# A second Q/K layout (16 partitions per head, longer DMA rows) for some steps, with masked grams, reworked norm sums and a retuned schedule

A Trainium2 kernel in Tile, reviewed for correctness before it was run.

## The reference

~~~python
import numpy as np
def setup_inputs():
    batch, heads, seq, dim = 8, 12, 512, 64
    return {
        "Q": np.random.randn(batch, heads, seq, dim).astype(np.float32),
        "K": np.random.randn(batch, heads, seq, dim).astype(np.float32),
        "V": np.random.randn(batch, heads, seq, dim).astype(np.float32),
    }
def reference(Q: np.ndarray, K: np.ndarray, V: np.ndarray) -> np.ndarray:
    Q_norm = Q / (np.linalg.norm(Q, axis=-2, keepdims=True) + 1e-10)
    K_norm = K / (np.linalg.norm(K, axis=-2, keepdims=True) + 1e-10)
    attn = np.einsum('bhnd,bhne->bhde', Q_norm, K_norm)
    attn = np.exp(attn - np.max(attn, axis=-1, keepdims=True))
    attn = attn / (np.sum(attn, axis=-1, keepdims=True) + 1e-10)
    return np.einsum('bhnd,bhde->bhne', V, attn).astype(np.float32)
import numpy as _np_drawn
_drawn = setup_inputs
def setup_inputs():
    _np_drawn.random.seed(176970710)
    return _drawn()
~~~

## The kernel before

This version passed the check below.

~~~python
from contextlib import ExitStack
import concourse.bass as bass
import concourse.tile as tile
from concourse import bass_utils, mybir
from concourse._compat import with_exitstack
from concourse.masks import make_identity
F32 = mybir.dt.float32
BF16 = mybir.dt.bfloat16
AF = mybir.ActivationFunctionType
ALU = mybir.AluOpType
PAR = {'NB': {'qk': 7, 'v': 3, 'vb': 2, 'qm': 2, 'sq': 2, 'vt': 2, 'so': 6, 'sm': 2, 'ab': 4},
 'TAIL': 3,
 'FINE': (0,),
 'ACTQ': True,
 'X': 1.27,
 'R': {'ck': 14.3601,
       'q': -46.9145,
       'sq': -4.5261,
       'sk': 21.309,
       'gr': 31.9137,
       's1': -8.269,
       'rd': 14.1273,
       'nn': -13.565,
       'pw': -22.1669,
       'kx': 16.8281,
       'lg': -36.3133,
       'qs': 14.727,
       'ex': 7.4539,
       'nm': 23.5766,
       'cv': -5.1919,
       'vt': 13.5707,
       'vc': 31.4911,
       'ou': -17.6156,
       'oc': 6.4318},
 'BIAS': {('cv', 'DVE'): 12.3272,
          ('vc', 'ACT'): 5.2627,
          ('oc', 'DVE'): 7.9654,
          ('q0', 'ACT'): -9.0842,
          ('sk', 'ACT'): 4.174,
          ('sk', 'DVE'): 5.4091,
          ('cv', 'ACT'): 0.906,
          ('cv', 'POOL'): -0.1651,
          ('ck', 'DVE'): -11.8527,
          ('ck', 'ACT'): -10.4645,
          ('ck', 'POOL'): -15.4937,
          ('oc', 'ACT'): 4.7795,
          ('sq', 'DVE'): -12.3114,
          ('sq', 'ACT'): -21.9953,
          ('q0', 'DVE'): -28.6804,
          ('q0', 'POOL'): -29.3142,
          ('vc', 'DVE'): -20.4676},
 'QK_PACE': 0.9356,
 'V_FROM': 0.0874,
 'V_PACE': 0.7666,
 'ST_LAG': 6.0835,
 'SPLIT': 3,
 'HALF': (10, 11),
 'WAKE': ('SP',),
 'CUTS': ((0, 0, 6, 0, 124), (0, 0, 6, 124, 128), (0, 6, 16, 0, 128), (1, 0, 16, 0, 128))}
D = 64
T = 32
TT = T // 2
HU = 4
LN_EXP = 6
LO, HI = slice(0, D), slice(D, 2 * D)
class Order:
    HOP = 0.06
    SLACK = 0.05
    QUEUE = 8
    FLIGHT = 2.0
    CHUNK, FETCH, FIRST = 256, 6.1, 190
    def __init__(self, size, port):
        self.pieces = {}
        self.size = size
        self.port = port
    def add(self, key, engines, after, behind, rank, emit):
        after, behind = (tuple(a for a in x if a is not None) for x in (after, behind))
        self.pieces[key] = (engines, after, behind, rank, emit)
    def pause(self, begin, cost, n, done):
        k0, k1 = (self.count - self.FIRST) // self.CHUNK, (self.count + n - self.FIRST) // self.CHUNK
        wait = 0.0
        if k1 > k0 and k1 >= 0:
            at = begin + cost * (self.FIRST + self.CHUNK * k1 - self.count) / n
            wait = max(0.0, self.last + self.FETCH - at)
            if done:
                self.last = at + wait
        if done:
            self.count += n
        return wait
    def run(self):
        end, begun, free, landed, order = {}, {}, {}, [], []
        self.count, self.last, held = 0, -9.0, 0.0
        self.idle = 0.0
        todo = dict(self.pieces)
        while todo:
            best = []
            for key, (engines, after, behind, rank, _) in todo.items():
                if any(a not in end for a in after + behind):
                    continue
                ready = max([end[a] + self.HOP for a in after] + [begun[a] for a in behind], default=0.7)
                pick = None
                for eng, cost in engines.items():
                    begin = max(ready, free.get(eng, 0.7))
                    if eng == "DMA":
                        if len(landed) >= self.QUEUE:
                            begin = max(begin, landed[-self.QUEUE])
                        done = max(begin + self.FLIGHT, landed[-1] if landed else 0.0) + cost
                        busy = begin + 0.45
                    else:
                        cost, bias = cost if isinstance(cost, tuple) else (cost, 0.0)
                        if self.port(key, eng):
                            begin = max(begin, held)
                        if eng == "PE":
                            cost += self.pause(begin, cost, self.size(key), False)
                        done = busy = begin + cost
                        done += bias
                    if pick is None or done < pick[0]:
                        pick = (done, begin, busy, eng, done if eng == "DMA" else busy)
                best.append((pick[1], rank, key, pick))
            first = min(b[0] for b in best)
            begin, rank, key, (_, _, busy, eng, done) = min(
                (b for b in best if b[0] <= first + self.SLACK), key=lambda b: (b[1], b[0], str(b[2])))
            end[key] = done
            begun[key] = begin
            free[eng] = busy
            if eng == "DMA":
                if landed:
                    self.idle += max(0.0, begin + self.FLIGHT - landed[-1])
                landed.append(done)
            if self.port(key, eng):
                held = busy
            if eng == "PE":
                self.pause(begin, todo[key][0]["PE"], self.size(key), True)
            order.append((begin, len(order), key, eng))
            del todo[key]
        self.end = end
        self.order = sorted(order)
        return [(self.pieces[key][4], eng) for _, _, key, eng in self.order]
@with_exitstack
def kernel_body(
    ctx: ExitStack,
    tc: tile.TileContext,
    Q: bass.AP,
    K: bass.AP,
    V: bass.AP,
    out: bass.AP,
):
    nc = tc.nc
    B, H, N, _ = Q.shape
    assert N == 16 * T and Q.shape[3] == D
    S = B * H // (2 * HU)
    W = S // 2
    TAIL = PAR["TAIL"]
    FINE = PAR["FINE"]
    Qf, Kf = (x.rearrange("b h (p t) d -> (b h p) (t d)", t=TT).rearrange("(w r e p) x -> w e p r x", r=2, e=2, p=128)
              for x in (Q, K))
    Vu = V.rearrange("b h (p t) d -> (b h p) (t d)", t=T).rearrange("(w r p) x -> w r p x", r=2, p=128)
    Of = out.rearrange("b h (p j) d -> (b h p) (j d)", j=TT).rearrange("(w r e p) x -> w e p r x", r=2, e=2, p=128)
    ctx.enter_context(tc.manual_schedule())
    NB = PAR["NB"]
    edge = ctx.enter_context(tc.tile_pool(name="edge", bufs=1))
    qp = ctx.enter_context(tc.tile_pool(name="qp", bufs=NB["qk"]))
    vp = ctx.enter_context(tc.tile_pool(name="vp", bufs=NB["v"]))
    vbp = ctx.enter_context(tc.tile_pool(name="vbp", bufs=NB["vb"]))
    qmp = ctx.enter_context(tc.tile_pool(name="qmp", bufs=NB["qm"]))
    sqp = ctx.enter_context(tc.tile_pool(name="sqp", bufs=NB["sq"]))
    vtp = ctx.enter_context(tc.tile_pool(name="vtp", bufs=NB["vt"]))
    sop = ctx.enter_context(tc.tile_pool(name="sop", bufs=NB["so"]))
    abp = ctx.enter_context(tc.tile_pool(name="abp", bufs=NB["ab"]))
    const = ctx.enter_context(tc.tile_pool(name="const", bufs=1))
    small = ctx.enter_context(tc.tile_pool(name="small", bufs=NB["sm"]))
    ps_v = ctx.enter_context(tc.tile_pool(name="ps_v", bufs=1, space=bass.MemoryType.PSUM))
    ps_l = ctx.enter_context(tc.tile_pool(name="ps_l", bufs=1, space=bass.MemoryType.PSUM))
    ps_o = ctx.enter_context(tc.tile_pool(name="ps_o", bufs=2, space=bass.MemoryType.PSUM))
    grams_only = ExitStack()
    ps_g = grams_only.enter_context(tc.tile_pool(name="ps_g", bufs=1, space=bass.MemoryType.PSUM))
    late = {}
    def late_pool():
        if not late:
            grams_only.close()
            late["p"] = ctx.enter_context(tc.tile_pool(name="ps_t", bufs=4, space=bass.MemoryType.PSUM))
        return late["p"]
    qk32, qkb, sq, v32, vb, gram, st, s2, nn, r12, kqs, lg, ls, ex, ab, vps, vt, po, so = ({} for _ in range(19))
    def cols(c):
        return slice(0, T) if c is None else slice(c * TT, (c + 1) * TT)
    def copy(eng, o, i):
        if eng == "ACT":
            nc.scalar.copy(o, i)
        elif eng == "DVE":
            nc.vector.tensor_copy(o, i)
        else:
            nc.gpsimd.tensor_scalar(out=o, in0=i, scalar1=1.0, scalar2=0.0, op0=ALU.mult, op1=ALU.add)
    def load_qk(s, x, c):
        w, e = divmod(s, 2)
        if (s, x) not in qk32:
            qk32[s, x] = qp.tile([128, T, D], F32, name="qk32")
        issue = nc.scalar if (s, x) == (0, 1) and PAR["ACTQ"] else nc.sync
        o = qk32[s, x][:, cols(c)].rearrange("p t d -> p (t d)")
        i = (Qf, Kf)[x][w, e]
        if c is None:
            issue.dma_start(out=o.rearrange("p (r x) -> p r x", r=2), in_=i)
        else:
            issue.dma_start(out=o, in_=i[:, c])
    def load_v(w, r):
        v32[w, r] = vp.tile([128, T, D], F32, name="v32")
        nc.sync.dma_start(out=v32[w, r].rearrange("p t d -> p (t d)"), in_=Vu[w, r])
    def store(s, i):
        if s == S - PAR["SPLIT"]:
            for r, j0, j1, a, b in PAR["CUTS"]:
                nc.sync.dma_start(out=Of[s // 2, s % 2, a:b, r, j0 * D:j1 * D], in_=so[s][a:b, r, j0:j1].rearrange("p j d -> p (j d)"))
        elif s in PAR["HALF"]:
            for r in range(2):
                nc.sync.dma_start(out=Of[s // 2, s % 2, :, r], in_=so[s][:, r].rearrange("p j d -> p (j d)"))
        elif i is None:
            nc.sync.dma_start(out=Of[s // 2, s % 2], in_=so[s].rearrange("p r j d -> p r (j d)"))
        else:
            nc.sync.dma_start(out=Of[s // 2, s % 2, :, i], in_=so[s][:, i].rearrange("p j d -> p (j d)"))
    def heads(c):
        return slice(0, 2) if c is None else slice(c, c + 1)
    def cast_qk(eng, s, x, c):
        if (s, x) not in qkb:
            qkb[s, x] = qmp.tile([128, TT, 2, D], BF16, name="qb" if x == 0 else "kb")
        copy(eng, qkb[s, x][:, :, heads(c)], qk32[s, x][:, cols(c)].rearrange("p (r t) d -> p t r d", t=TT))
    def square(eng, s, x, c):
        if s not in sq:
            sq[s] = sqp.tile([128, 2, TT, 2, D], BF16, name="sq")
        o, i = sq[s][:, x, :, heads(c)], qkb[s, x][:, :, heads(c)]
        if eng == "ACT":
            nc.scalar.activation(o, i, AF.Square)
        else:
            nc.vector.tensor_tensor(out=o, in0=i, in1=i, op=ALU.mult)
    def grams(s):
        gram[s] = ps_g.tile([128, HU, 4, 2 * D], F32, name="gram")
        for t in range(TT):
            for h in range(HU):
                q, k = (qkb[s, x][32 * h:32 * (h + 1), t].rearrange("p r d -> p (r d)") for x in range(2))
                nc.tensor.matmul(gram[s][:, h, 0], k, q, start=(t == 0), stop=(t == TT - 1))
    def sums(s):
        st[s] = ps_l.tile([D, 4, 2 * D], F32, name="l")
        for t in range(0, TT, 4):
            for x in range(2):
                nc.tensor.matmul(st[s][32 * x:32 * (x + 1)].rearrange("p t d -> p (t d)"), hm,
                                 sq[s][:, x, t:t + 4].rearrange("p t r d -> p (t r d)"), start=(t == 0), stop=(t == TT - 4))
    def fold(s):
        s2[s] = small.tile([D, 2 * D], F32, name="s2")
        nc.vector.tensor_reduce(out=s2[s], in_=st[s].rearrange("p t d -> p d t"), axis=mybir.AxisListType.X, op=ALU.add)
    def norms(s):
        nn[s] = ps_l.tile([128, 2 * HU], F32, name="l")
        nc.tensor.matmul(nn[s], s2[s], sel, start=True, stop=True)
    def powers(s):
        ln = small.tile([128, 2 * HU], F32, name="ln")
        r12[s] = small.tile([128, 2 * HU], F32, name="r12")
        nc.scalar.activation(ln, nn[s], AF.Ln, bias=tiny[:, 0:1])
        nc.scalar.activation(r12[s], ln, AF.Exp, scale=-0.5)
    def scale_k(s):
        kqs[s] = small.tile([128, HU, 2 * D], F32, name="kqs")
        nc.vector.tensor_tensor(out=kqs[s], in0=gram[s][:, :, 0], in1=r12[s][:, HU:, None].to_broadcast([128, HU, 2 * D]), op=ALU.mult)
    def logits(s):
        for h in range(HU):
            nc.tensor.transpose(gram[s][:, h, 1], kqs[s][:, h], ident)
    def scales_q(s, r):
        if r == 0:
            ls[s] = small.tile([128, HU, D], F32, name="ls")
        half = (LO, HI)[r]
        nc.vector.tensor_tensor(out=ls[s][half], in0=gram[s][half, :, 1, half], in1=r12[s][half, :HU, None].to_broadcast([D, HU, D]), op=ALU.mult)
    def exps(s):
        ex[s] = small.tile([128, HU, D], F32, name="ex")
        nc.scalar.activation(ex[s].rearrange("p h d -> p (h d)"), ls[s].rearrange("p h d -> p (h d)"), AF.Exp)
    def normalise(s):
        z = small.tile([128, HU], F32, name="z")
        nc.vector.tensor_reduce(out=z, in_=ex[s], axis=mybir.AxisListType.X, op=ALU.add)
        ri = small.tile([128, HU], F32, name="rinv")
        nc.vector.reciprocal(ri, z)
        rb = small.tile([128, HU, 2], F32, name="rb")
        nc.vector.tensor_tensor(out=rb, in0=ri[:, :, None].to_broadcast([128, HU, 2]),
                                in1=side[:, None, :].to_broadcast([128, HU, 2]), op=ALU.mult)
        ab[s] = abp.tile([128, HU, 2, D], BF16, name="ab")
        nc.vector.tensor_tensor(out=ab[s], in0=ex[s][:, :, None, :].to_broadcast([128, HU, 2, D]),
                                in1=rb[:, :, :, None].to_broadcast([128, HU, 2, D]), op=ALU.mult)
    def cast_v(eng, w, r, c):
        if w not in vb:
            vb[w] = vbp.tile([128, TT, 2, D, 2], BF16, name="vb")
        copy(eng, vb[w][:, :, r, :, c], v32[w, r][:, cols(c)])
    def vtrans(w, q, f):
        js = range(4 * q, 4 * q + 4) if f is None else range(4 * q + 2 * f, 4 * q + 2 * f + 2)
        pool = ps_v if f is None else late_pool()
        ps = vps[w, q, f] = pool.tile([128, len(js), 128], F32, name="vps")
        for n, j in enumerate(js):
            nc.tensor.transpose(ps[:, n], vb[w][:, j].rearrange("p r d c -> p (r d c)").bitcast(F32), ident)
    def vcopy(eng, w, q, f):
        if w not in vt:
            vt[w] = vtp.tile([128, TT, 128, 2], BF16, name="vt")
        o = vt[w][:, 4 * q:4 * q + 4] if f is None else vt[w][:, 4 * q + 2 * f:4 * q + 2 * f + 2]
        copy(eng, o.rearrange("p j x c -> p (j x c)"), vps[w, q, f].rearrange("p j x -> p (j x)").bitcast(BF16))
    def outs(s, x):
        w, half = divmod(s, 2)
        po[s, x] = ps_o.tile([128, 4, 2, D], F32, name="po")
        for j in range(4):
            for h in range(HU):
                x16 = slice(16 * (4 * half + h), 16 * (4 * half + h + 1))
                v = vt[w][:, 4 * x + j, x16, :].rearrange("p x c -> p (x c)")
                nc.tensor.matmul(po[s, x][32 * h:32 * (h + 1), j].rearrange("p r d -> p (r d)"), v,
                                 ab[s][:, h].rearrange("p r d -> p (r d)"), start=True, stop=True, tile_position=(0, 32 * h))
    def ocopy(eng, s, x):
        if x == 0:
            so[s] = sop.tile([128, 2, TT, D], F32, name="so")
        copy(eng, so[s][:, :, 4 * x:4 * x + 4].rearrange("p r j d -> p j r d"), po[s, x])
    pad = edge.tile([128, 96], F32, name="pad")
    nc.gpsimd.memset(pad[:1], 0.0)
    for n, queue in enumerate(PAR["WAKE"]):
        (nc.scalar if queue == "ACT" else nc.sync).dma_start(out=pad[16 * (n + 1):16 * (n + 2), 0:16], in_=K.rearrange("b h n d -> (b h n) d")[0:16, 0:16])
    def parts(s):
        return (0, 1) if s in FINE else (None,)
    for c in parts(0):
        load_qk(0, 0, c)
        load_qk(0, 1, c)
    nc.scalar.add_instruction(mybir.InstLoadActFuncSet(
        name=nc.get_next_instruction_name(), engine=mybir.EngineType.Activation, ins=[], outs=[], act_func_set_id=LN_EXP))
    ident = const.tile([128, 128], F32, name="ident")
    make_identity(nc, ident)
    hm = const.tile([128, 32], BF16, name="hm")
    nc.gpsimd.memset(hm, 0.0)
    own = const.tile([128, HU], F32, name="own")
    nc.vector.tensor_reduce(out=own, in_=ident.rearrange("p (h i) -> p h i", h=HU), axis=mybir.AxisListType.X, op=ALU.add)
    nc.vector.tensor_copy(hm[:, 0:HU], own)
    sel = const.tile([D, 2 * HU], F32, name="sel")
    for x in range(2):
        nc.gpsimd.tensor_copy(sel[:, HU * x:HU * (x + 1)], ident[0:D, 32 * x:32 * x + HU])
    tiny = const.tile([128, 1], F32, name="tiny")
    nc.gpsimd.memset(tiny, 1e-20)
    side = const.tile([128, 2], F32, name="side")
    nc.vector.tensor_reduce(out=side, in_=ident.rearrange("p (r d) -> p r d", r=2), axis=mybir.AxisListType.X, op=ALU.add)
    def size(key):
        n = {"gr": 128, "s1": 16, "nn": 4, "lg": 8, "vt": 8, "ou": 32}[key[0]]
        return n // 2 if key[0] == "vt" and key[-1] is not None else n
    LOCK = {"ck", "q0", "sq", "sk", "nm", "cv"}
    def port(key, eng):
        return eng == "POOL" or eng == "DVE" and key[0] in LOCK
    plan = Order(size, port)
    X = PAR["X"]
    R, BIAS = PAR["R"], PAR["BIAS"]
    def v_at(v):
        return PAR["V_FROM"] + PAR["V_PACE"] * (v / W)
    CHOICE = ("ck", "q0", "sq", "sk", "cv", "vc", "oc")
    def piece(key, engines, after, behind, rank, fn, *args):
        if key[0] in CHOICE:
            engines = {e: (c, BIAS.get((key[0], e), 0.0)) for e, c in engines.items()}
            plan.add(key, engines, after, behind, rank, lambda eng: fn(eng, *args))
        else:
            plan.add(key, engines, after, behind, rank, lambda eng: fn(*args))
    def back(kind, i, n, *rest):
        return (kind, i - n, *rest) if i - n >= 0 else None
    def every(kind, s, *mid):
        return [(kind, s, *mid, c) for c in parts(s)] if s >= 0 else []
    def two(c, fixed, each):
        return fixed + each * (T if c is None else TT) * D / 1000
    def uses(i):
        s, x = divmod(i, 2)
        return every("ck" if x else "q0", s)
    last = None
    for s in range(S):
        for c in parts(s):
            for x in range(2):
                key = ("l" + "qk"[x], s, c)
                piece(key, {"DMA": 2 * X if c is None else X}, uses(2 * s + x - NB["qk"]), [last],
                      PAR["QK_PACE"] * ((s + 0.5 * (c or 0)) / S), load_qk, s, x, c)
                last = key
    SM = NB["sm"]
    for s in range(S):
        for c in parts(s):
            dve, act, tt = two(c, 0.16, 0.52), two(c, 0.18, 0.84), two(c, 0.16, 0.52)
            for x, (load, cast, sqr, rank) in enumerate((("lq", "q0", "sq", "q"), ("lk", "ck", "sk", "ck"))):
                free = [("gr", s - NB["qm"])] + every(sqr, s - NB["qm"]) if s >= NB["qm"] else []
                piece((cast, s, c), {"DVE": dve, "ACT": act, "POOL": 2 * dve}, [(load, s, c)] + free, [], R[rank] + 0.01 * s, cast_qk, s, x, c)
                piece((sqr, s, c), {"DVE": tt, "ACT": act}, [(cast, s, c), back("s1", s, NB["sq"])], [], R[sqr] + 0.01 * s, square, s, x, c)
        piece(("gr", s), {"PE": 1.2}, every("ck", s) + every("q0", s) + [back("qs", s, 1, 0), back("qs", s, 1, 1)], [], R["gr"] + 0.01 * s, grams, s)
        piece(("s1", s), {"PE": 1.2}, every("sk", s) + every("sq", s) + [back("pw", s, 1)], [], R["s1"] + 0.01 * s, sums, s)
        piece(("rd", s), {"DVE": 0.69}, [("s1", s), back("nn", s, SM)], [], R["rd"] + 0.01 * s, fold, s)
        piece(("nn", s), {"PE": 0.3}, [("rd", s)], [], R["nn"] + 0.01 * s, norms, s)
        piece(("pw", s), {"ACT": 0.52}, [("nn", s), back("qs", s, SM, 0), back("qs", s, SM, 1)], [], R["pw"] + 0.01 * s, powers, s)
        piece(("kx", s), {"DVE": 0.69}, [("gr", s), ("pw", s), back("lg", s, SM)], [], R["kx"] + 0.01 * s, scale_k, s)
        piece(("lg", s), {"PE": 0.7}, [("kx", s)], [], R["lg"] + 0.01 * s, logits, s)
        for r in range(2):
            piece(("qs", s, r), {"DVE": 0.43}, [("lg", s), back("ex", s, SM)], [("qs", s, 0)] if r else [], R["qs"] + 0.01 * s, scales_q, s, r)
        piece(("ex", s), {"ACT": 0.425}, [("qs", s, 0), ("qs", s, 1), back("nm", s, SM)], [], R["ex"] + 0.01 * s, exps, s)
        piece(("nm", s), {"DVE": 1.55}, [("ex", s)] + [back("ou", s, NB["ab"], x) for x in range(4)], [], R["nm"] + 0.01 * s, normalise, s)
    def turns(w):
        return [(q, f) for q in range(4) for f in ((0, 1) if w == W - 1 and q >= TAIL else (None,))]
    last, turned = None, None
    for w in range(W):
        for r in range(2):
            n = 2 * w + r - NB["v"]
            free = [("cv", n // 2, n % 2, h) for h in range(2)] if n >= 0 else []
            piece(("lv", w, r), {"DMA": 2 * X}, free, [last], v_at(w + 0.5 * r), load_v, w, r)
            last = ("lv", w, r)
            for c in range(2):
                free = [("vt", w - NB["vb"], *t) for t in turns(w - NB["vb"])] if w >= NB["vb"] else []
                piece(("cv", w, r, c), {"POOL": 1.4, "DVE": 0.72, "ACT": 1.34},
                      [("lv", w, r)] + free, [("cv", w, r, 0)] if c else [], R["cv"] + 0.01 * (4 * w + 2 * r + c), cast_v, w, r, c)
        for n, (q, f) in enumerate(turns(w)):
            if f is None:
                before = turns(w)[n - 1] if n else turns(w - 1)[-1] if w else None
                wait = [("vc", w if n else w - 1, *before)] if before else []
            else:
                wait = [("qs", S - 1, 0), ("qs", S - 1, 1)] + ([("vc", w, *turns(w)[n - 4])] if n >= 4 and turns(w)[n - 4][1] is not None else [])
            piece(("vt", w, q, f), {"PE": 0.5 if f is not None else 0.68}, [("cv", w, r, c) for r in range(2) for c in range(2)] + wait, [turned],
                  R["vt"] + 0.02 * w, vtrans, w, q, f)
            turned = ("vt", w, q, f)
            copies = {"ACT": 0.6, "DVE": 0.42} if f is not None else {"ACT": 1.01, "DVE": 0.69}
            free = [("ou", 2 * (w - NB["vt"]) + e, x) for e in range(2) for x in range(4)] if w >= NB["vt"] else []
            piece(("vc", w, q, f), copies, [("vt", w, q, f)] + free, [("vc", w, *turns(w)[n - 1])] if n else [], R["vc"] + 0.02 * w, vcopy, w, q, f)
    def halves(s):
        return (None,)
    for s in range(S):
        for x in range(4):
            n = 4 * s + x - 2
            wait = [("oc", n // 4, n % 4)] if n >= 0 else []
            order = [("ou", s, x - 1) if x else back("ou", s, 1, 3)]
            piece(("ou", s, x), {"PE": 0.56}, [("vc", s // 2, *t) for t in turns(s // 2) if t[0] == x] + [("nm", s)] + wait, order, R["ou"] + 0.01 * s, outs, s, x)
            free = ([("st", s - NB["so"], i) for i in halves(s - NB["so"])] if x == 0 and s >= NB["so"] else [])
            order = [("oc", s, x - 1) if x else back("oc", s, 1, 3)]
            piece(("oc", s, x), {"ACT": 0.6, "DVE": 0.69}, [("ou", s, x)] + free, order, R["oc"] + 0.01 * s, ocopy, s, x)
        last = None
        for i in halves(s):
            order = [("st", s, 0) if i else ("st", s - 1, halves(s - 1)[-1]) if s else None]
            piece(("st", s, i), {"DMA": 2 * X if i is None else X}, [("oc", s, x) for x in range(4)], order, v_at(0.5 * s) + PAR["ST_LAG"], store, s, i)
    ahead = [(k, 0, c) for c in parts(0) for k in ("lq", "lk")]
    for (emit, eng), (_, _, key, _) in zip(plan.run(), plan.order):
        if key not in ahead:
            emit(eng)
_INS = ['Q', 'K', 'V']
_OUTS = [((8, 12, 512, 64), 'float32')]
def kernel(**inputs):
    import numpy as _np
    import concourse.bacc as _bacc
    import concourse.tile as _tile
    from concourse import mybir as _mybir
    from concourse.bass_utils import run_bass_kernel_spmd as _run
    nc = _bacc.Bacc("TRN2", target_bir_lowering=False, num_devices=1)
    arrays, args = {}, []
    for name in _INS:
        a = _np.ascontiguousarray(inputs[name])
        if a.dtype.kind in "iu":
            a = a.astype(_np.int64)
        arrays[f"in_{name}_dram"] = a
        args.append(nc.dram_tensor(f"in_{name}_dram", a.shape, _mybir.dt.from_np(a.dtype), kind="ExternalInput").ap())
    for i, (shape, dtype) in enumerate(_OUTS):
        dt = _mybir.dt.from_np(_np.dtype(dtype))
        args.append(nc.dram_tensor(f"out_{i}_dram", shape, dt, kind="ExternalOutput").ap())
    with _tile.TileContext(nc) as tc:
        kernel_body(tc, *args)
    r = _run(nc, [arrays], core_ids=[0])
    got = tuple(r.results[0][f"out_{i}_dram"] for i in range(len(_OUTS)))
    return got[0]
~~~

## The change

For steps 1 to 4 the kernel loads Q and K with 16 partitions per head, so each DMA row is 8 KiB contiguous instead of two 4 KiB runs. A 32-row matmul then holds two heads, so Q is cast into two parity-masked copies and one matmul yields both heads' grams. The two diagonal blocks are scaled by the K norms, then added and transposed by one matmul with a stacked identity. The sums of squares are split per operand over four PSUM quadrants so that the square buffers halve, and the list planner's ranks and biases are retuned.

~~~diff
--- before.py
+++ after.py
@@ -12,52 +12,59 @@
  'TAIL': 3,
  'FINE': (0,),
  'ACTQ': True,
  'X': 1.27,
- 'R': {'ck': 14.3601,
-       'q': -46.9145,
-       'sq': -4.5261,
-       'sk': 21.309,
-       'gr': 31.9137,
-       's1': -8.269,
-       'rd': 14.1273,
-       'nn': -13.565,
-       'pw': -22.1669,
-       'kx': 16.8281,
-       'lg': -36.3133,
-       'qs': 14.727,
-       'ex': 7.4539,
-       'nm': 23.5766,
-       'cv': -5.1919,
-       'vt': 13.5707,
-       'vc': 31.4911,
-       'ou': -17.6156,
-       'oc': 6.4318},
- 'BIAS': {('cv', 'DVE'): 12.3272,
-          ('vc', 'ACT'): 5.2627,
-          ('oc', 'DVE'): 7.9654,
-          ('q0', 'ACT'): -9.0842,
-          ('sk', 'ACT'): 4.174,
-          ('sk', 'DVE'): 5.4091,
-          ('cv', 'ACT'): 0.906,
-          ('cv', 'POOL'): -0.1651,
-          ('ck', 'DVE'): -11.8527,
-          ('ck', 'ACT'): -10.4645,
-          ('ck', 'POOL'): -15.4937,
-          ('oc', 'ACT'): 4.7795,
-          ('sq', 'DVE'): -12.3114,
-          ('sq', 'ACT'): -21.9953,
-          ('q0', 'DVE'): -28.6804,
-          ('q0', 'POOL'): -29.3142,
-          ('vc', 'DVE'): -20.4676},
- 'QK_PACE': 0.9356,
- 'V_FROM': 0.0874,
- 'V_PACE': 0.7666,
- 'ST_LAG': 6.0835,
+ 'R': {'ck': -22.4355,
+       'q': -58.979,
+       'sq': 8.8953,
+       'sk': 87.461,
+       'gr': 115.1078,
+       's1': 72.6482,
+       'rd': 61.2414,
+       'nn': -14.167,
+       'pw': -122.7448,
+       'kx': -4.8738,
+       'lg': -47.4763,
+       'qs': -27.9749,
+       'ex': 38.4008,
+       'nm': -4.3242,
+       'cv': -20.2888,
+       'vt': 86.5781,
+       'vc': -27.908,
+       'ou': 26.3559,
+       'oc': 86.0175},
+ 'BIAS': {('cv', 'DVE'): 3.5472,
+          ('vc', 'ACT'): 33.8237,
+          ('oc', 'DVE'): 9.7574,
+          ('q0', 'ACT'): 8.6126,
+          ('sk', 'ACT'): -50.3485,
+          ('sk', 'DVE'): 76.2585,
+          ('cv', 'ACT'): 2.2132,
+          ('cv', 'POOL'): 3.0663,
+          ('ck', 'DVE'): 28.4022,
+          ('ck', 'ACT'): -2.9809,
+          ('ck', 'POOL'): -27.8906,
+          ('oc', 'ACT'): 9.3321,
+          ('sq', 'DVE'): 33.0171,
+          ('sq', 'ACT'): 32.675,
+          ('q0', 'DVE'): -43.3867,
+          ('q0', 'POOL'): -44.9347,
+          ('vc', 'DVE'): 6.6412,
+          ('q1', 'DVE'): -47.1557,
+          ('q1', 'ACT'): 31.7402,
+          ('q1', 'POOL'): -58.5001},
+ 'QK_PACE': 15.9432,
+ 'V_FROM': 1.2527,
+ 'V_PACE': 10.4878,
+ 'ST_LAG': 17.0031,
  'SPLIT': 3,
+ 'LONG': (1, 2, 3, 4),
+ 'XL': 1.2575,
  'HALF': (10, 11),
  'WAKE': ('SP',),
- 'CUTS': ((0, 0, 6, 0, 124), (0, 0, 6, 124, 128), (0, 6, 16, 0, 128), (1, 0, 16, 0, 128))}
+ 'CUTS': ((0, 0, 6, 0, 124), (0, 0, 6, 124, 128), (0, 6, 16, 0, 128), (1, 0, 16, 0, 128)),
+ 'SQ4': 1,
+ 'GL': 1.9}
 D = 64
 T = 32
 TT = T // 2
 HU = 4
@@ -150,11 +157,12 @@
     assert N == 16 * T and Q.shape[3] == D
     S = B * H // (2 * HU)
     W = S // 2
     TAIL = PAR["TAIL"]
-    FINE = PAR["FINE"]
+    FINE, LONG = PAR["FINE"], PAR["LONG"]
     Qf, Kf = (x.rearrange("b h (p t) d -> (b h p) (t d)", t=TT).rearrange("(w r e p) x -> w e p r x", r=2, e=2, p=128)
               for x in (Q, K))
+    Ql, Kl = (x.rearrange("b h (p t) d -> (b h p) (t d)", t=T).rearrange("(w r e p) x -> w e r p x", r=2, e=2, p=4 * T // 2) for x in (Q, K))
     Vu = V.rearrange("b h (p t) d -> (b h p) (t d)", t=T).rearrange("(w r p) x -> w r p x", r=2, p=128)
     Of = out.rearrange("b h (p j) d -> (b h p) (j d)", j=TT).rearrange("(w r e p) x -> w e p r x", r=2, e=2, p=128)
     ctx.enter_context(tc.manual_schedule())
     NB = PAR["NB"]
@@ -162,8 +170,9 @@
     qp = ctx.enter_context(tc.tile_pool(name="qp", bufs=NB["qk"]))
     vp = ctx.enter_context(tc.tile_pool(name="vp", bufs=NB["v"]))
     vbp = ctx.enter_context(tc.tile_pool(name="vbp", bufs=NB["vb"]))
     qmp = ctx.enter_context(tc.tile_pool(name="qmp", bufs=NB["qm"]))
+    kbp = ctx.enter_context(tc.tile_pool(name="kbp", bufs=NB["qm"]))
     sqp = ctx.enter_context(tc.tile_pool(name="sqp", bufs=NB["sq"]))
     vtp = ctx.enter_context(tc.tile_pool(name="vtp", bufs=NB["vt"]))
     sop = ctx.enter_context(tc.tile_pool(name="sop", bufs=NB["so"]))
     abp = ctx.enter_context(tc.tile_pool(name="abp", bufs=NB["ab"]))
@@ -196,9 +205,12 @@
             qk32[s, x] = qp.tile([128, T, D], F32, name="qk32")
         issue = nc.scalar if (s, x) == (0, 1) and PAR["ACTQ"] else nc.sync
         o = qk32[s, x][:, cols(c)].rearrange("p t d -> p (t d)")
         i = (Qf, Kf)[x][w, e]
-        if c is None:
+        if s in LONG:
+            for r, half in enumerate((LO, HI)):
+                issue.dma_start(out=o[half], in_=(Ql, Kl)[x][w, e, r])
+        elif c is None:
             issue.dma_start(out=o.rearrange("p (r x) -> p r x", r=2), in_=i)
         else:
             issue.dma_start(out=o, in_=i[:, c])
     def load_v(w, r):
@@ -217,51 +229,94 @@
             nc.sync.dma_start(out=Of[s // 2, s % 2, :, i], in_=so[s][:, i].rearrange("p j d -> p (j d)"))
     def heads(c):
         return slice(0, 2) if c is None else slice(c, c + 1)
     def cast_qk(eng, s, x, c):
+        if s in LONG:
+            qkb[s, x] = kbp.tile([128, T, D], BF16, name="kb")
+            copy(eng, qkb[s, x], qk32[s, x])
+            return
         if (s, x) not in qkb:
-            qkb[s, x] = qmp.tile([128, TT, 2, D], BF16, name="qb" if x == 0 else "kb")
+            if x:
+                qkb[s, x] = kbp.tile([128, T, D], BF16, name="kb").rearrange("p (t r) d -> p t r d", r=2)
+            else:
+                qkb[s, x] = qmp.tile([128, 2, T, D], BF16, name="qb")[:, 0].rearrange("p (t r) d -> p t r d", r=2)
         copy(eng, qkb[s, x][:, :, heads(c)], qk32[s, x][:, cols(c)].rearrange("p (r t) d -> p t r d", t=TT))
+    def mask_q(eng, s, r):
+        if (s, 0) not in qkb:
+            qkb[s, 0] = qmp.tile([128, 2, T, D], BF16, name="qb")
+        o, i, m = qkb[s, 0][:, r], qk32[s, 0], par[:, r:r + 1]
+        if eng == "ACT":
+            nc.scalar.activation(o, i, AF.Copy, scale=m)
+        else:
+            (nc.vector if eng == "DVE" else nc.gpsimd).tensor_scalar(out=o, in0=i, scalar1=m, scalar2=0.0, op0=ALU.mult, op1=ALU.add)
     def square(eng, s, x, c):
-        if s not in sq:
-            sq[s] = sqp.tile([128, 2, TT, 2, D], BF16, name="sq")
-        o, i = sq[s][:, x, :, heads(c)], qkb[s, x][:, :, heads(c)]
+        if (s, x) not in sq:
+            sq[s, x] = sqp.tile([128, TT, 2, D], BF16, name="sq")
+        if s in LONG:
+            o, i = sq[s, x].rearrange("p t r d -> p (t r) d"), qkb[s, 1] if x else qk32[s, 0]
+        else:
+            o, i = sq[s, x][:, :, heads(c)], qkb[s, x][:, :, heads(c)]
         if eng == "ACT":
             nc.scalar.activation(o, i, AF.Square)
         else:
             nc.vector.tensor_tensor(out=o, in0=i, in1=i, op=ALU.mult)
     def grams(s):
         gram[s] = ps_g.tile([128, HU, 4, 2 * D], F32, name="gram")
         for t in range(TT):
             for h in range(HU):
-                q, k = (qkb[s, x][32 * h:32 * (h + 1), t].rearrange("p r d -> p (r d)") for x in range(2))
-                nc.tensor.matmul(gram[s][:, h, 0], k, q, start=(t == 0), stop=(t == TT - 1))
-    def sums(s):
-        st[s] = ps_l.tile([D, 4, 2 * D], F32, name="l")
-        for t in range(0, TT, 4):
-            for x in range(2):
-                nc.tensor.matmul(st[s][32 * x:32 * (x + 1)].rearrange("p t d -> p (t d)"), hm,
-                                 sq[s][:, x, t:t + 4].rearrange("p t r d -> p (t r d)"), start=(t == 0), stop=(t == TT - 4))
+                p = slice(32 * h, 32 * (h + 1))
+                if s in LONG:
+                    o = gram[s][:, h, 0:2]
+                    q, k = qkb[s, 0][p, :, 2 * t:2 * t + 2].rearrange("p r t d -> p r (t d)"), qkb[s, 1][p, 2 * t:2 * t + 2].rearrange("p t d -> p (t d)")
+                else:
+                    o = gram[s][:, h, 0]
+                    q, k = (qkb[s, x][p, t].rearrange("p r d -> p (r d)") for x in range(2))
+                nc.tensor.matmul(o, k, q, start=(t == 0), stop=(t == TT - 1))
+    def sums(s, x):
+        if s not in st:
+            st[s] = ps_l.tile([128, 8 * D], F32, name="l")
+        m = hm[:, 1] if s in LONG else hm[:, 0]
+        for n in range(4):
+            b = 32 * (2 * x + n % 2)
+            nc.tensor.matmul(st[s][b:b + 32], m, sq[s, x][:, 4 * n:4 * n + 4].rearrange("p t r d -> p (t r d)"), start=(n < 2), stop=(n >= 2))
     def fold(s):
-        s2[s] = small.tile([D, 2 * D], F32, name="s2")
-        nc.vector.tensor_reduce(out=s2[s], in_=st[s].rearrange("p t d -> p d t"), axis=mybir.AxisListType.X, op=ALU.add)
+        d = D if s in LONG else 2 * D
+        s2[s] = small.tile([128, 2 * D], F32, name="s2")[:, 0:d]
+        nc.vector.tensor_reduce(out=s2[s], in_=st[s].rearrange("p (t d) -> p d t", d=d), axis=mybir.AxisListType.X, op=ALU.add)
     def norms(s):
-        nn[s] = ps_l.tile([128, 2 * HU], F32, name="l")
-        nc.tensor.matmul(nn[s], s2[s], sel, start=True, stop=True)
+        nn[s] = ps_l.tile([128, 12], F32, name="l")
+        if s in LONG:
+            for r, half in enumerate((LO, HI)):
+                nc.tensor.matmul(nn[s][half], s2[s], sel[:, 1 + r], start=True, stop=True)
+        else:
+            nc.tensor.matmul(nn[s], s2[s], sel[:, 0], start=True, stop=True)
     def powers(s):
-        ln = small.tile([128, 2 * HU], F32, name="ln")
-        r12[s] = small.tile([128, 2 * HU], F32, name="r12")
+        ln = small.tile([128, 12], F32, name="ln")
+        r12[s] = small.tile([128, 12], F32, name="r12")
         nc.scalar.activation(ln, nn[s], AF.Ln, bias=tiny[:, 0:1])
         nc.scalar.activation(r12[s], ln, AF.Exp, scale=-0.5)
-    def scale_k(s):
-        kqs[s] = small.tile([128, HU, 2 * D], F32, name="kqs")
-        nc.vector.tensor_tensor(out=kqs[s], in0=gram[s][:, :, 0], in1=r12[s][:, HU:, None].to_broadcast([128, HU, 2 * D]), op=ALU.mult)
+    def scale_k(s, n):
+        if n == 0:
+            kqs[s] = small.tile([128, HU, 2 * D], F32, name="kqs")
+        if s in LONG:
+            half = (LO, HI)[n]
+            nc.vector.tensor_tensor(
+                out=kqs[s][half].rearrange("p (g x) (r d) -> p r g x d", x=2, r=2), in0=gram[s][half, :, 0:2, half].rearrange("p (r g) x d -> p r g x d", r=2),
+                in1=r12[s][half, HU:].rearrange("p (r g x) -> p r g x", r=2, x=2)[:, :, :, :, None].to_broadcast([D, 2, 2, 2, D]), op=ALU.mult)
+        else:
+            nc.vector.tensor_tensor(out=kqs[s], in0=gram[s][:, :, 0], in1=r12[s][:, HU:2 * HU, None].to_broadcast([128, HU, 2 * D]), op=ALU.mult)
     def logits(s):
         for h in range(HU):
-            nc.tensor.transpose(gram[s][:, h, 1], kqs[s][:, h], ident)
+            if s in LONG:
+                nc.tensor.matmul(gram[s][:, h, 2, LO], kqs[s][:, h], eye2, start=True, stop=True)
+            else:
+                nc.tensor.transpose(gram[s][:, h, 1], kqs[s][:, h], ident)
     def scales_q(s, r):
         if r == 0:
             ls[s] = small.tile([128, HU, D], F32, name="ls")
+        if s in LONG:
+            nc.vector.tensor_tensor(out=ls[s], in0=gram[s][:, :, 2, LO], in1=r12[s][:, :HU, None].to_broadcast([128, HU, D]), op=ALU.mult)
+            return
         half = (LO, HI)[r]
         nc.vector.tensor_tensor(out=ls[s][half], in0=gram[s][half, :, 1, half], in1=r12[s][half, :HU, None].to_broadcast([D, HU, D]), op=ALU.mult)
     def exps(s):
         ex[s] = small.tile([128, HU, D], F32, name="ex")
@@ -317,32 +372,43 @@
     nc.scalar.add_instruction(mybir.InstLoadActFuncSet(
         name=nc.get_next_instruction_name(), engine=mybir.EngineType.Activation, ins=[], outs=[], act_func_set_id=LN_EXP))
     ident = const.tile([128, 128], F32, name="ident")
     make_identity(nc, ident)
-    hm = const.tile([128, 32], BF16, name="hm")
+    hm = const.tile([128, 2, 32], BF16, name="hm")
     nc.gpsimd.memset(hm, 0.0)
-    own = const.tile([128, HU], F32, name="own")
-    nc.vector.tensor_reduce(out=own, in_=ident.rearrange("p (h i) -> p h i", h=HU), axis=mybir.AxisListType.X, op=ALU.add)
-    nc.vector.tensor_copy(hm[:, 0:HU], own)
-    sel = const.tile([D, 2 * HU], F32, name="sel")
+    own, head = const.tile([128, HU], F32, name="own"), const.tile([128, 2 * HU], F32, name="head")
+    for o, n, i in ((own, 0, HU), (head, 1, 2 * HU)):
+        nc.vector.tensor_reduce(out=o, in_=ident.rearrange("p (h i) -> p h i", h=i), axis=mybir.AxisListType.X, op=ALU.add)
+        nc.vector.tensor_copy(hm[:, n, 0:i], o)
+    par = const.tile([128, 2], F32, name="par")
+    nc.vector.tensor_reduce(out=par, in_=ident.rearrange("p (h r i) -> p r h i", h=HU, r=2), axis=mybir.AxisListType.XY, op=ALU.add)
+    both = const.tile([128, 2, 2 * HU], F32, name="both")
     for x in range(2):
-        nc.gpsimd.tensor_copy(sel[:, HU * x:HU * (x + 1)], ident[0:D, 32 * x:32 * x + HU])
+        nc.vector.tensor_tensor(out=both[:, x], in0=ident[:, 64 * x:64 * x + 2 * HU], in1=ident[:, 64 * x + 32:64 * x + 32 + 2 * HU], op=ALU.add)
+    sel = const.tile([128, 3, 12], F32, name="sel")
+    nc.gpsimd.memset(sel[:, 0, 2 * HU:12], 0.0)
+    for x in range(2):
+        nc.gpsimd.tensor_copy(sel[:, 0, HU * x:HU * (x + 1)], both[:, x, 0:HU])
+        nc.gpsimd.tensor_copy(sel[:, 1 + x, 0:HU], both[:, 0, HU * x:HU * (x + 1)])
+        nc.gpsimd.tensor_copy(sel[:, 1 + x, HU:12], both[:, 1])
+    eye2 = const.tile([128, D], F32, name="eye2")
+    nc.vector.tensor_tensor(out=eye2, in0=ident[:, LO], in1=ident[:, HI], op=ALU.add)
     tiny = const.tile([128, 1], F32, name="tiny")
     nc.gpsimd.memset(tiny, 1e-20)
     side = const.tile([128, 2], F32, name="side")
     nc.vector.tensor_reduce(out=side, in_=ident.rearrange("p (r d) -> p r d", r=2), axis=mybir.AxisListType.X, op=ALU.add)
     def size(key):
-        n = {"gr": 128, "s1": 16, "nn": 4, "lg": 8, "vt": 8, "ou": 32}[key[0]]
+        n = {"gr": 128, "s1": 8, "nn": 8 if key[1] in LONG else 4, "lg": 16 if key[1] in LONG else 8, "vt": 8, "ou": 32}[key[0]]
         return n // 2 if key[0] == "vt" and key[-1] is not None else n
-    LOCK = {"ck", "q0", "sq", "sk", "nm", "cv"}
+    LOCK = {"ck", "q0", "q1", "sq", "sk", "nm", "cv"}
     def port(key, eng):
         return eng == "POOL" or eng == "DVE" and key[0] in LOCK
     plan = Order(size, port)
     X = PAR["X"]
     R, BIAS = PAR["R"], PAR["BIAS"]
     def v_at(v):
         return PAR["V_FROM"] + PAR["V_PACE"] * (v / W)
-    CHOICE = ("ck", "q0", "sq", "sk", "cv", "vc", "oc")
+    CHOICE = ("ck", "q0", "q1", "sq", "sk", "cv", "vc", "oc")
     def piece(key, engines, after, behind, rank, fn, *args):
         if key[0] in CHOICE:
             engines = {e: (c, BIAS.get((key[0], e), 0.0)) for e, c in engines.items()}
             plan.add(key, engines, after, behind, rank, lambda eng: fn(eng, *args))
@@ -355,35 +421,45 @@
     def two(c, fixed, each):
         return fixed + each * (T if c is None else TT) * D / 1000
     def uses(i):
         s, x = divmod(i, 2)
-        return every("ck" if x else "q0", s)
+        return every("ck", s) if x else every("q0", s) + (every("q1", s) + every("sq", s) if s in LONG else [])
     last = None
     for s in range(S):
         for c in parts(s):
             for x in range(2):
                 key = ("l" + "qk"[x], s, c)
-                piece(key, {"DMA": 2 * X if c is None else X}, uses(2 * s + x - NB["qk"]), [last],
+                piece(key, {"DMA": (2 if c is None else 1) * (PAR["XL"] if s in LONG else X)}, uses(2 * s + x - NB["qk"]), [last],
                       PAR["QK_PACE"] * ((s + 0.5 * (c or 0)) / S), load_qk, s, x, c)
                 last = key
     SM = NB["sm"]
     for s in range(S):
         for c in parts(s):
             dve, act, tt = two(c, 0.16, 0.52), two(c, 0.18, 0.84), two(c, 0.16, 0.52)
             for x, (load, cast, sqr, rank) in enumerate((("lq", "q0", "sq", "q"), ("lk", "ck", "sk", "ck"))):
                 free = [("gr", s - NB["qm"])] + every(sqr, s - NB["qm"]) if s >= NB["qm"] else []
-                piece((cast, s, c), {"DVE": dve, "ACT": act, "POOL": 2 * dve}, [(load, s, c)] + free, [], R[rank] + 0.01 * s, cast_qk, s, x, c)
-                piece((sqr, s, c), {"DVE": tt, "ACT": act}, [(cast, s, c), back("s1", s, NB["sq"])], [], R[sqr] + 0.01 * s, square, s, x, c)
-        piece(("gr", s), {"PE": 1.2}, every("ck", s) + every("q0", s) + [back("qs", s, 1, 0), back("qs", s, 1, 1)], [], R["gr"] + 0.01 * s, grams, s)
-        piece(("s1", s), {"PE": 1.2}, every("sk", s) + every("sq", s) + [back("pw", s, 1)], [], R["s1"] + 0.01 * s, sums, s)
-        piece(("rd", s), {"DVE": 0.69}, [("s1", s), back("nn", s, SM)], [], R["rd"] + 0.01 * s, fold, s)
+                long = s in LONG and x == 0
+                fn = (mask_q, s, 0) if long else (cast_qk, s, x, c)
+                piece((cast, s, c), {"DVE": dve, "ACT": act, "POOL": 1.5 * dve}, [(load, s, c)] + free, [], R[rank] + 0.01 * s, *fn)
+                if long:
+                    piece(("q1", s, c), {"DVE": dve, "ACT": act, "POOL": 1.5 * dve}, [(load, s, c)] + free, [], R[rank] + 0.01 * s, mask_q, s, 1)
+                piece((sqr, s, c), {"ACT": act} if long else {"DVE": tt, "ACT": act}, [(load if long else cast, s, c), back("s1", s, 1, x)], [],
+                      R[sqr] + 0.01 * s, square, s, x, c)
+        lng = s in LONG
+        scaled = lambda n: [back("qs", s, n, r) for r in range(1 if s - n in LONG else 2)]
+        piece(("gr", s), {"PE": 1.9 if lng else 1.2}, every("ck", s) + every("q0", s) + (every("q1", s) if lng else []) + scaled(1), [],
+              R["gr"] + 0.01 * s, grams, s)
+        for x in range(2):
+            piece(("s1", s, x), {"PE": 0.6}, every("sk" if x else "sq", s) + [back("pw", s, 1)], [], R["s1"] + 0.01 * s, sums, s, x)
+        piece(("rd", s), {"DVE": 0.69}, [("s1", s, 0), ("s1", s, 1), back("nn", s, SM)], [], R["rd"] + 0.01 * s, fold, s)
         piece(("nn", s), {"PE": 0.3}, [("rd", s)], [], R["nn"] + 0.01 * s, norms, s)
-        piece(("pw", s), {"ACT": 0.52}, [("nn", s), back("qs", s, SM, 0), back("qs", s, SM, 1)], [], R["pw"] + 0.01 * s, powers, s)
-        piece(("kx", s), {"DVE": 0.69}, [("gr", s), ("pw", s), back("lg", s, SM)], [], R["kx"] + 0.01 * s, scale_k, s)
-        piece(("lg", s), {"PE": 0.7}, [("kx", s)], [], R["lg"] + 0.01 * s, logits, s)
-        for r in range(2):
+        piece(("pw", s), {"ACT": 0.52}, [("nn", s)] + scaled(SM), [], R["pw"] + 0.01 * s, powers, s)
+        for n in range(2 if lng else 1):
+            piece(("kx", s, n), {"DVE": 0.69}, [("gr", s), ("pw", s), back("lg", s, SM)], [("kx", s, 0)] if n else [], R["kx"] + 0.01 * s, scale_k, s, n)
+        piece(("lg", s), {"PE": 1.5 if lng else 0.7}, [("kx", s, n) for n in range(2 if lng else 1)], [], R["lg"] + 0.01 * s, logits, s)
+        for r in range(1 if lng else 2):
             piece(("qs", s, r), {"DVE": 0.43}, [("lg", s), back("ex", s, SM)], [("qs", s, 0)] if r else [], R["qs"] + 0.01 * s, scales_q, s, r)
-        piece(("ex", s), {"ACT": 0.425}, [("qs", s, 0), ("qs", s, 1), back("nm", s, SM)], [], R["ex"] + 0.01 * s, exps, s)
+        piece(("ex", s), {"ACT": 0.425}, scaled(0) + [back("nm", s, SM)], [], R["ex"] + 0.01 * s, exps, s)
         piece(("nm", s), {"DVE": 1.55}, [("ex", s)] + [back("ou", s, NB["ab"], x) for x in range(4)], [], R["nm"] + 0.01 * s, normalise, s)
     def turns(w):
         return [(q, f) for q in range(4) for f in ((0, 1) if w == W - 1 and q >= TAIL else (None,))]
     last, turned = None, None
@@ -401,9 +477,9 @@
             if f is None:
                 before = turns(w)[n - 1] if n else turns(w - 1)[-1] if w else None
                 wait = [("vc", w if n else w - 1, *before)] if before else []
             else:
-                wait = [("qs", S - 1, 0), ("qs", S - 1, 1)] + ([("vc", w, *turns(w)[n - 4])] if n >= 4 and turns(w)[n - 4][1] is not None else [])
+                wait = [("qs", S - 1, r) for r in range(1 if S - 1 in LONG else 2)] + ([("vc", w, *turns(w)[n - 4])] if n >= 4 and turns(w)[n - 4][1] is not None else [])
             piece(("vt", w, q, f), {"PE": 0.5 if f is not None else 0.68}, [("cv", w, r, c) for r in range(2) for c in range(2)] + wait, [turned],
                   R["vt"] + 0.02 * w, vtrans, w, q, f)
             turned = ("vt", w, q, f)
             copies = {"ACT": 0.6, "DVE": 0.42} if f is not None else {"ACT": 1.01, "DVE": 0.69}
~~~

## The check

The check is the build for the chip, then a run in the instruction-level simulator with its race detector on. The run must end, and the outputs must be finite and agree with the reference within bounds. The ways it can end:

A. it passes
B. a data race: two accesses to the same memory (SBUF, PSUM or DRAM) that nothing orders, a PSUM bank conflict among them
C. a semaphore race: a wait that different increments can meet, or an increment or clear that is not ordered with a wait and can change what the wait sees
D. deadlock or hang: instructions wait on each other for ever, whether the build finds the cycle, the simulator stops, or the run times out
E. NaN or inf turns up in an output or on the way
F. wrong values: finite, but they differ from the reference by more than the check allows
G. a read of memory that was never written or still holds another tile's data, or an access out of bounds
H. the build refuses the kernel: no space, an operand or instruction that the hardware rules do not allow, or a check of the builder such as low-precision accumulation
I. the chip stops the program with an error

## The review, before the run

**Layout.** `Ql` is 1536 rows of 2048, split `(w r e p)` with p=64. The head index is 16w+8r+4e+h, the same as in `Qf`. Partition 64r+16h+i holds head (r,h). Q and K share this layout, so the contraction over n matches, and V and the output are unaffected.

**Grams, long steps.** Row block hh holds heads g=2hh and 2hh+1. `par[p, r]` is 1 where (p%32)//16 equals r. The output is `gram[s][:, h, 0:2]`, 256 columns inside bank h, with one row tile per bank as before. Only the LO/LO and HI/HI blocks are read. In `scale_k`, hh=2r+g and parity x map to column h=2g+x of half r. The two pieces write all 128×4×128 of `kqs`. `eye2` then adds both halves and leaves (r,dq) rows by dk columns, which is what `scales_q` and `exps` expect.

**Norms.** `sums` writes quadrants 64x and 64x+32, with n=0,1 starting and n=2,3 accumulating. The skill page on PSUM gives clearing per bank and quadrant, so the four groups do not disturb each other. All 128 rows of `st` are written before `fold`. `both` picks rows 64x+j and 64x+32+j. `sel[:, 0]` reproduces the old Q/K columns. `sel[:, 1+r]` gives Q heads 4r..4r+3, then all eight K heads. Every column of `sel` is written. The unused columns 8 to 11 give Ln(1e-20), which is finite, and their `r12` values are never read on short steps.

**Slots.**
- `qk32`, 7 slots: `uses` now includes `q1` and `sq` for long steps, because `square` reads `qk32[s, 0]` there.
- `qb` and `kb`, 2 each: the writer waits on `gr` and the square of s-2. `q0` or `q1` may allocate first, and both carry that wait.
- `sq`, 2 slots for two tiles per step: `back("s1", s, 1, x)` keeps at most one live tile per x.
- `l`, 1 bank: both `s1` pieces follow `pw(s-1)`, `rd` follows both, and `nn` follows `rd`.
- gram: `scaled(1)` waits on one `qs` after a long step and on two otherwise.
- `kqs`: allocated at n=0, with n=1 behind it and `lg` after both.

Emission is sorted by planned begin and every `after` adds its end time, so no instruction is emitted ahead of its producer or slot release. The new ranks and biases only break ties or choose engines.

**Engines.** The biases keep `q0` and `q1` off ACT, so the masks run as `tensor_scalar` on DVE or Pool with a `[128,1]` scalar. No Pool instruction touches PSUM. Each DVE instruction has at most one PSUM input.

**Space.** `qm`+`kb`+`sq` is 16+8+8 KiB, against 16+16 before. Large pools stay at 196 KiB. The small and const pools bring the total to about 212,032 bytes per partition with 32-byte padding. The usable space on the skill page for SBUF is about 208 KiB. It fits by under 1 KiB, and coarser padding could break it. PSUM stays at 4+1+1+2 banks.

**Least trust: `scale_k`.** Its operands have four free dims (r,g,x,d), while the DVE page on scalar operands describes tensor_tensor as three 3-D patterns. Merged separately, the output is r,(g x),d; the gram is (r g),x,d; the norms are (r g x),d. Each fits three dims, provided the lowering merges per operand. The shapes look chosen for that.

A smaller doubt is `st[s][b:b + 32]` at partition 96 without `tile_position`, which `outs` passes explicitly. The old `sums` inferred column 32 and `grams` infers row 96, so inference at column 96 is likely.

**Numerics.** Casts are still bf16, the long Q norm squares fp32 input, and the logits merge in fp32.

Chances: A 78%, B 2%, C 1%, D 4%, E 1%, F 3%, G 2%, H 8%, I 1%.

Forecast: A

## The result

The version passed the check. It also gave the right result on a Trainium2 chip.

## Which parts matter

Each of these was run through the same check:

- the change without its part at lines 365 to 405 (from `piece(key, {"DMA": 2 * X if c is None else X}, uses(2 * s + x - NB["qk`) of the kernel before: was refused by the build ("ValueError: min() iterable argument is empty /   line 517, in kernel: kernel_body(tc, *args) /   line 494, in kernel_body: for (emit, eng), (_, _, key, _) in zip(plan.run(), plan.order):")

## Why

The version passed the check and was right on the chip. The one other run reverted only lines 365 to 405 of the kernel before, where the planner's pieces from the loads to the V transposes are registered; the remaining points rest on reading the code, and each slip below marked "not run" is reasoning.

**Planner names.** `Order.run` takes a piece only when every name it waits on is in `end`. In the run without lines 365 to 405, `uses` still asked for `every("q1", s)` on long steps, but no `("q1", s, c)` piece was registered. Position 2 is Q of step 1, and with seven `qk32` slots the load at position 9, `("lk", 4, None)`, waits on its `q1`. That wait could never be met. The candidate list ended empty and `min(b[0] for b in best)` raised the printed ValueError. In the full change every name has its piece: `q1` exists exactly where `uses` asks for it. `s1` and `kx` carry their new index in producer and waiter alike, and `scaled` asks for one `qs` piece after a long step and two otherwise.

**Reuse of `qk32`.** On long steps Q is read three times: by the two `mask_q` calls and by `square`, which takes `qk32[s, 0]`. `uses` waits for all three before the slot is loaded again. Leaving out `sq` would let the plan place the new load before the old tile's last reader; what the build makes of that was not run.

**Norm sums.** `b = 32 * (2 * x + n % 2)` gives each operand two quadrants, and `start=(n < 2), stop=(n >= 2)` opens and closes each quadrant's own two-matmul group. Since `hm` is zero outside its indicator columns, all 128 rows of `st` are written and finite. This matters because `norms` contracts over all 128 rows, and a zero in `sel` would not cancel a NaN. With `start=(n == 0)` the second quadrant of each operand would begin without a clear and could add to older contents (not run). Likewise `nc.gpsimd.memset(sel[:, 0, 2 * HU:12], 0.0)` is needed: without it the short-step matmul would read unwritten columns (not run).

**Bank `l`.** Both `s1` pieces wait for `pw` of the step before, `rd` waits for both, and `nn` follows `rd`. One slot is therefore enough.

**Index maps.** Partition 64r+16h+i holds head 4r+h. The row block of 32 numbered 2r+g holds two heads, separated by `par`. `scale_k` pairs block 2r+g and parity x with norm index 4r+2g+x and writes column 2g+x of half r. `eye2` then adds the even-token and odd-token products. Exchanging `g` and `x` in one pattern would leave every size equal, so no shape check would catch it; that operand would then no longer merge to three dimensions, and if the build still took it the values would be finite and wrong (not run).

**Operand rank.** The `scale_k` operands carry four free dimensions as written. Each merges to at most three by its own strides: the output over (g x), the gram over (r g), the norms over (r g x). The build accepted it and the values are right. Whether and where the lowering merges them is not shown.

**Space.** The tiles add up to about 212,032 bytes per partition by the count in the review. The build found room; how much was left is not shown.

**Not settled.** No run isolates the layout, the masks, the quadrant sums or the merge by `eye2`. They are shown correct together, for the run made. Nothing printed shows whether the new schedule is faster. The two-slot `sq` count also assumes that any free slot may serve the next tile.

## On a chip

A simulator pass alone would leave open how real PSUM clears and keeps its written-bits across the four quadrants that `sums` opens in one bank, and whether engine accesses to a bank collide on silicon; the right result on the Trainium2 chip answers the values for the run made. The clearing rule rests on the Trainium skill, "PSUM — Partial Sum Buffer", which states that on trn2 a starting matmul clears bits per bank and 32-partition quadrant. Nothing shown gives chip timing.

## The review in hindsight

The forecast was right. What decided it was following the head index from the new DMA view through `par`, the gram blocks, `sel` and `eye2` to the rows that `scales_q` expects, and then counting slot releases piece by piece. The statement that `uses` "now includes `q1` and `sq` for long steps" is the dependency that the one reverted run touches: there the name `q1` had no piece and the planner stopped.

The named weakest spot, the four-dimensional operands of `scale_k`, was worked out to fit three dimensions each and did hold. The column-96 matmul without `tile_position` also held.

Two statements went further than their proof. "The biases keep `q0` and `q1` off ACT" was asserted without comparing planned times. The bias gaps make it likely. Each helper also has an ACT branch, but nothing printed shows whether that branch ran or is right, so the statement deserved a check. That two slots suffice for the `sq` count of "at most one live tile per x" rests on any free slot being able to serve the next tile, which the review did not say.

## What to carry to other kernels

When a list planner is extended with new pieces, check that every name in a wait list is registered for exactly the steps that ask for it; in the reverted run one missing name emptied the candidate list and the build stopped. When a step kind changes which buffer an operation reads, check that the slot release names that reader. When sums are spread over several PSUM quadrants by separate matmuls, as in `sums`, check that each quadrant has its own starting matmul and that every row contracted later has been written.
